# A change to a kernel

A Trainium2 kernel in raw Bass for eight cores. Each change is traced through the code before it is run; then its result is given, and at the end why.

## The inputs

From the reference program:

~~~python
D_MODEL = 1024
BATCH = 16
SEQ = 2048
DEPTH = 1
HEAD_DIM = 64
HEADS_PER_GROUP = 4
DILATION_GROUPS = ((128, 1), (512, 4), (2048, 16))
N_ATT_GROUPS = len(DILATION_GROUPS)
N_ATT_HEADS = N_ATT_GROUPS * HEADS_PER_GROUP
ATT_WIDTH = N_ATT_HEADS * HEAD_DIM
ATT_OUT_WIDTH = HEADS_PER_GROUP * HEAD_DIM
BLOCK = 128
POOL_WINDOWS = (2, 4, 8, 16)
N_POOL_GROUPS = len(POOL_WINDOWS)
POOL_WIDTH = D_MODEL
POOL_GROUP_WIDTH = POOL_WIDTH // N_POOL_GROUPS
IN_WIDTH = 3 * ATT_WIDTH + POOL_WIDTH + 2 * D_MODEL
D_FF = -(-8 * D_MODEL // (3 * 256)) * 256
N_ADA = 6
DEEPNORM_ALPHA = (2.0 * DEPTH) ** 0.25
DEEPNORM_BETA = (8.0 * DEPTH) ** -0.25
LN_EPS = 1e-5
kernel_name = "hybrid_dilated_attn_pool_deepnorm_adaln"
def setup_inputs(seed: int = 0) -> dict:
    key = jax.random.key(seed)
    ks = jax.random.split(key, 20)
    f32 = jnp.float32
    nrm = lambda k, shape, s: jax.random.normal(k, shape, f32) * s
    w_in = nrm(ks[3], (DEPTH, D_MODEL, IN_WIDTH), D_MODEL ** -0.5)
    w_in = w_in.at[:, :, 2 * ATT_WIDTH:3 * ATT_WIDTH].multiply(DEEPNORM_BETA)
    return {
        "x": nrm(ks[0], (BATCH, SEQ, D_MODEL), 1.0),
        "c": nrm(ks[1], (BATCH, D_MODEL), 1.0),
        "w_ada": nrm(ks[2], (DEPTH, D_MODEL, N_ADA * D_MODEL), 0.5 * D_MODEL ** -0.5),
        "b_ada": nrm(ks[4], (DEPTH, N_ADA * D_MODEL), 0.02),
        "w_in": w_in,
        "w_branch_att": nrm(ks[5], (DEPTH, ATT_OUT_WIDTH, D_MODEL), ATT_OUT_WIDTH ** -0.5),
        "w_pool_group": nrm(ks[6], (DEPTH, N_POOL_GROUPS, POOL_GROUP_WIDTH, POOL_GROUP_WIDTH), POOL_GROUP_WIDTH ** -0.5),
        "pool_scale": 1.0 + nrm(ks[7], (DEPTH, POOL_WIDTH), 0.1),
        "w_branch_pool": nrm(ks[8], (DEPTH, POOL_WIDTH, D_MODEL), POOL_WIDTH ** -0.5),
        "w_out": nrm(ks[9], (DEPTH, D_MODEL, D_MODEL), DEEPNORM_BETA * D_MODEL ** -0.5),
        "ln1_g": 1.0 + nrm(ks[10], (DEPTH, D_MODEL), 0.02),
        "ln1_b": nrm(ks[11], (DEPTH, D_MODEL), 0.02),
        "w_gate": nrm(ks[12], (DEPTH, D_MODEL, D_FF), D_MODEL ** -0.5),
        "w_up": nrm(ks[13], (DEPTH, D_MODEL, D_FF), D_MODEL ** -0.5),
        "w_down": nrm(ks[14], (DEPTH, D_FF, D_MODEL), DEEPNORM_BETA * D_FF ** -0.5),
        "ln2_g": 1.0 + nrm(ks[15], (DEPTH, D_MODEL), 0.02),
        "ln2_b": nrm(ks[16], (DEPTH, D_MODEL), 0.02),
    }
~~~

## The kernel

This version passes the check below. Parts that the changes do not touch are left out, as marked.

~~~python
import contextlib
import math
from collections import namedtuple
import numpy as np
import concourse.bass as bass
import concourse.mybir as mybir
from concourse.ap import AP
from concourse.bass_utils import run_bass_kernel_spmd
F32 = mybir.dt.float32
BF16 = mybir.dt.bfloat16
ALU = mybir.AluOpType
AF = mybir.ActivationFunctionType
P = 128
D = 1024
KC = 8
S = 2048
HALF = 1024
NB = 2
N_CORES = 8
DFF = 2816
NFC = 22
ALPHA = 2.0 ** 0.25
LN_EPS = 1e-5
DIL = (1, 4, 16)
NBLK = (16, 4, 1)
POOL_W = (2, 4, 8, 16)
NW = 6
FGROUPS = ((0, 6), (6, 14), (14, 22))
Turn = namedtuple("Turn", "bank full free extra taken")
Load = namedtuple("Load", "slot landed")
def alibi_slopes_np(n):
    def pow2(m):
        start = 2.0 ** (-8.0 / m)
        return [start ** (i + 1) for i in range(m)]
    if math.log2(n).is_integer():
        s = pow2(n)
    else:
        c = 2 ** math.floor(math.log2(n))
        s = pow2(c) + pow2(2 * c)[0::2][: n - c]
    return np.array(sorted(s, reverse=True), dtype=np.float32)
# ... lines 41 to 65 left out
def alternate(units, fills, per):
    out = []
    for u in units:
        out += u
        for _ in range(per):
            if fills:
                out += fills.pop(0)
    return out
def spread(fill, n):
    out = []
    done = 0
    for i in range(n):
        upto = (len(fill) * (i + 1) + n - 1) // n
        out.append(fill[done:upto])
        done = upto
    return out
class WorkOrder:
    def __init__(self):
        self.steps = []
        self.wide = []
        self.halved = []
        self.sums = []
        self.n_units = 0
        fills = []
        for b in range(NB):
            fills = self.sequence(b, fills)
        for f in fills:
            self.put(f)
    def put(self, steps):
        for s in steps:
            if s[0] == "feed":
                self.feed(*s[1:])
            elif s[0] == "paired":
                self.paired(*s[1:])
            elif s[0] == "visit_all":
                while self.wide:
                    self.visit(self.wide, 1)
                for queue in (self.halved, self.sums):
                    if queue:
                        self.visit(queue, len(queue))
            elif s[0] == "visit_to":
                while len(self.wide) > s[1]:
                    self.visit(self.wide, 1)
            else:
                self.steps.append(s)
    def unit(self):
        self.n_units += 1
        return (self.n_units - 1) % 7
    def feed(self, key, m, c0, w, halved):
        queue, step = self.halved if halved else self.wide, ("feed", key, m, c0, w, self.unit())
        self.steps.append(step)
        queue.append((step, halved, m == 0, m == KC - 1))
        if halved and len(queue) > 5:
            self.visit(queue, 3)
        while not halved and len(queue) > 2:
            self.visit(queue, 1)
    def paired(self, key, m, c0, w, halved):
        self.steps.append(("square", key, m, c0, w, self.unit()))
        if m % 2 == 0:
            self.even = self.steps[-1]
            while len(self.wide) > 1:
                self.visit(self.wide, 1)
            return
        queue, step = self.sums if halved else self.wide, ("pair", key, m // 2, c0, w, self.unit(), self.even, self.steps[-1])
        self.steps.append(step)
        queue.append((step, halved, m == 1, m == KC - 1))
        if halved and len(queue) > 2:
            self.visit(queue, 2)
    def visit(self, queue, n):
        self.steps.append(("stat", tuple(queue.pop(0) for _ in range(n))))
    def run(self, units, fills=None, per=1):
        self.put(alternate(units, fills or [], per))
    def qk_units(self, b, ph):
        return [[("qk", b, ph, tt, mc)] for tt in range(4) for mc in range(2)]
    def v_units(self, b, g):
        return [[("v", b, g, pr)] for pr in range(8)]
    def pool_units(self, b, hf, g):
        proj = [[("pp", b, hf, g, gi)] for gi in range(4)]
        band = [[("band", b, hf, g, cc, tq)] for cc in range(2) for tq in range(2)]
        return proj, band
    def sequence(self, b, fills):
# ... lines 147 to 167 left out
        for ph in range(5):
# ... lines 169 to 181 left out
            for i, f in enumerate(fill):
                merged.append(f)
                merged += extra[len(extra) * i // 8:len(extra) * (i + 1) // 8]
            dealt += spread(merged, 4)
        pj, bd = zip(*[self.pool_units(b, 0, g) for g in range(4)])
# ... lines 187 to 194 left out
        if b > 0:
            for i in range(2):
                late = spread(fills[4 * i:4 * i + 4] if i == 0 else fills[4:], len(dealt[i]))
                dealt[i] = [f for j, f_ in enumerate(dealt[i]) for f in [f_] + late[j]]
        self.attention(b, dealt + tail)
# ... lines 200 to 205 left out
    def pooled(self, pj, bd):
        out = [[u] for u in pj[0]]
        for g in range(1, 4):
            out += [[p, d] for p, d in zip(pj[g], bd[g - 1])]
        return out
# ... lines 211 to 234 left out
    def merge_units(self, b, hf):
        g = [[("gate", b, hf, m, tt)] for m in range(KC) for tt in range(2)]
        c = [[("close", b, hf, m, tt)] for m in range(KC) for tt in range(2)]
        return [g[0], g[1] + c[0] + c[1]] + [g[i] + c[i] for i in range(2, 16)]
    def mix_units(self, b, hf, tt):
        out = []
        for m in range(KC):
            u = [("wo", b, hf, tt, m)]
            if tt == 1 and m < 2:
                u.append(("visit_to", 1 - m))
            if tt == 1 and m == 1:
                u.append(("mom", (b, hf, 1, 0), 0, 512))
            out.append(u + [("paired" if tt == 0 else "feed", (b, hf, 1, tt), m, tt * 512, 512, tt == 1)])
        return out
    def norm1_units(self, b, hf, tt):
        key = (b, hf, 1, tt)
        cen = [("cen", key, m, tt * 512, 512, tt) for m in range(KC)]
        fin = [[("scl", key, m, tt * 512, 512, tt), ("h2", b, hf, m, tt)] for m in range(KC)]
        out = [[cen[0]]]
        for m in range(KC):
            if m + 1 < KC:
                out.append([cen[m + 1]])
            out.append(fin[m])
        return out
    def norm2_units(self, b, hf, part, c0, w, si, lead=1):
        key = (b, hf, 2, part)
        cen = [("cen", key, m, c0, w, si) for m in range(KC)]
        out = [[cen[m]] for m in range(lead - 1)]
        for m in range(KC + 1):
            one = []
            if m > 0:
                one.append(("out", key, m - 1, c0, w))
            if m + lead <= KC:
                one.append(cen[m + lead - 1])
            out.append(one)
            if m < KC:
                out.append([("scl", key, m, c0, w, si)])
        return out
    def early_x(self, b):
        out = []
        for m in range(0, KC, 2):
            out += [[("xearly", b, m)], [("xearly", b, m + 1)]]
            out += [[("hcv", b, m + i, tt)] for i in range(2) for tt in range(4)]
        return out
    def up_block(self, b, hf, tt, before):
        for kk in range(KC):
            self.put([s for f in before.get(kk, []) for s in f])
            if kk < KC - 2:
                self.put([("upk", b, hf, tt, kk)])
        self.put([("upend", b, hf, tt)] + [("up", b, hf, 0, fl, tt) for fl in range(3)])
    def half(self, b, hf, fills):
        last = b == NB - 1 and hf == 1
        mom = lambda nrm, part, si, w=512: ("mom", (b, hf, nrm, part), si, w)
        rstd = lambda nrm, part, si, w=512: ("rstd", (b, hf, nrm, part), si, w)
        if hf == 1:
            pj, bd = zip(*[self.pool_units(b, 1, g) for g in range(4)])
            self.run([f for u in self.pooled(pj, bd) for f in u] + bd[3], fills, 1)
        merge = self.merge_units(b, hf)
        while fills:
            self.put(merge.pop(0))
            for f in fills[:2]:
# ... lines 296 to 302 left out
        self.run(mix1[:3])
        self.put([rstd(1, 0, 0)])
        self.put(na.pop(0))
        self.run(mix1[3:8], na, 2)
        x1 = [[("x1", b, hf, m, tt)] for tt in range(2) for m in range(KC)]
        bg = []
        for fg, (f0, f1) in enumerate(FGROUPS[:-1] if last else FGROUPS):
            nf = f1 - f0
            if fg == 0:
                self.up_block(b, hf, 0, {3: na + [[("visit_all",)]], 5: [[mom(1, 1, 1)], [rstd(1, 1, 1)]]})
                self.run([[("up", b, hf, 0, 3 + i, 0)] for i in range(3)], nb_, 4)
                self.up_block(b, hf, 1, {3: nb_})
                bg = x1
                self.run([[("up", b, hf, 0, 3 + i, 1)] for i in range(3)], bg, 3)
                while len(bg) > 4:
                    self.put(bg.pop(0))
            else:
                self.run([[("up", b, hf, fg, fl + i, tt)] for fl in range(0, nf, 2) for tt in range(2) for i in range(2)], bg, 1)
            if fg < len(FGROUPS) - 1:
                self.run([[("down", b, hf, fg, 2 * m2 + mi, tt * 512, 512)]
                          for m2 in range(4) for mi in range(2) for tt in range(2)], bg, 1)
                if fg == 0 and hf == 1 and b + 1 < NB:
                    bg = self.early_x(b + 1)
                if fg == 0 and last:
                    bg = [[("late_w", q)] for i in range(4) for q in (i, 4 + i)]
            elif not last:
                while bg:
                    self.put(bg.pop(0))
                bg = self.norm2_units(b, hf, 0, 0, 512, 0)
                for tt in range(2):
                    for m in range(KC):
                        self.put([("down", b, hf, fg, m, tt * 512, 512), ("paired", (b, hf, 2, tt), m, tt * 512, 512, True)])
                        if tt == 1 and m == 2:
                            self.put([mom(2, 0, 0)])
                        if tt == 1 and m == 3:
                            self.put([rstd(2, 0, 0)])
                        if tt == 1 and m >= 5:
                            self.put(bg.pop(0))
        if last:
            return self.closing(b, hf, bg)
        return ([[]] * 4 + [[("visit_all",)], [mom(2, 1, 1)], [rstd(2, 1, 1)]] + bg
                + self.norm2_units(b, hf, 1, 512, 512, 1))
    def closing(self, b, hf, bg):
        fg = len(FGROUPS) - 1
        nf = FGROUPS[fg][1] - FGROUPS[fg][0]
        mom = lambda part, si, w: ("mom", (b, hf, 2, part), si, w)
        rstd = lambda part, si, w: ("rstd", (b, hf, 2, part), si, w)
        self.run([[("up", b, hf, fg, fl, 0)] for fl in range(nf)], bg, 1)
        while bg:
            self.put(bg.pop(0))
        for m in range(KC):
            self.put([("down", b, hf, fg, m, 0, 512), ("paired", (b, hf, 2, 0), m, 0, 512, True)])
        up = [[("up", b, hf, fg, fl, 1)] for fl in range(nf)]
        self.put(up[0] + up[1] + [("visit_all",), mom(0, 0, 512)])
        self.put(up[2] + [rstd(0, 0, 512)])
        bg = self.norm2_units(b, hf, 0, 0, 512, 0)
        self.run(up[3:], bg, 2)
        self.put([("lnset",)])
        down = lambda m, q: ("down", b, hf, fg, m, 512 + 256 * q, 256)
        fed = lambda m, q: ("feed", (b, hf, 2, 1 + q), m, 512 + 256 * q, 256, False)
        self.put([("downa", down(m, 0)) for m in range(3)])
        for m in range(KC):
            self.put([down(m, 0), fed(m, 0)])
            if bg:
                self.put(bg.pop(0))
        for m in range(KC):
            self.put([down(m, 1)])
            if m == 0:
                self.put([("visit_all",), mom(1, 1, 256)])
            self.put([fed(m, 1)])
            if m == 0:
                self.put([rstd(1, 1, 256)])
                bg = self.norm2_units(b, hf, 1, 512, 256, 1, 5)
            elif m > 1:
                for f in bg[:2]:
                    self.put(f)
                bg = bg[2:]
        self.put([("visit_all",), mom(2, 0, 256)])
        for f in bg[:3]:
            self.put(f)
        self.put([rstd(2, 0, 256)])
        return bg[3:] + self.norm2_units(b, hf, 2, 768, 256, 0, 5)
class Counts:
    def __init__(self, steps):
        self.steps = steps
        self.value = {}
        self.taker = {}
        self.before = {}
        self.bank = {}
        self.load = {}
        self.loads_behind = {}
        self.buffer_free = {}
        self.out_flag = {}
        self.begun = {s[1]: 6 for s in steps if s[0] == "downa"}
        self.gate_place = {}
        self.gate_before = {}
        self.total = {}
        self.place = {s: i for i, s in enumerate(steps)}
        self.count_flags()
        self.count_banks()
        self.count_loads()
    def up_by(self, flag, step, n=1):
        self.total[flag] = self.total.get(flag, 0) + n
        self.value[flag, step] = self.total[flag]
    def count_flags(self):
        swap = 0
        cen, scl, n_out = {}, {}, 0
        ups = []
        for s in self.steps:
            k = s[0]
            if k == "feed" and cast_by_pool(s):
                self.up_by("cast", s)
            if k == "hmod":
                self.up_by("h_act" if s[2] % 2 == 0 else "h_dve", s)
            elif k == "hcv":
                self.up_by("h_dve", s)
            elif k in ("scale1", "ex", "att", "close", "feed", "square", "h2", "x1", "foldprep"):
                self.up_by(k, s)
            elif k in ("rden", "pair", "keysum"):
                self.up_by(k, s, 2)
            elif k == "scale2":
                self.up_by("scale2", s, 6)
            elif k == "mom":
                self.before[s] = cen.get(s[2], 0)
                self.up_by("mean", s)
                self.up_by("msq", s)
            elif k == "rstd":
                self.before[s] = scl.get(s[2], 0)
                self.up_by("lnvar", s)
                self.up_by("rstd", s)
            elif k == "cen":
                self.up_by("cen", s)
                cen[s[5]] = self.value["cen", s]
            elif k == "scl":
                self.up_by("scl", s)
                scl[s[5]] = self.value["scl", s]
            elif k == "out":
                self.up_by("out", s)
                self.up_by(("do", n_out % 8), s, 16)
                self.out_flag[s] = n_out % 8
                n_out += 1
            elif k == "up":
                ups.append(s)
                self.gate_place[s] = len(ups) % 4
                same = len(ups) > 4 and ups[-5][1:3] == s[1:3]
                self.gate_before[s] = (ups[-5], 1) if same else (("close", s[1], s[2], KC - 1, 1), 0)
            if k == "pp" and s[2] == 0 and s[4] == 3:
                self.up_by("uh", s)
            if (k == "qk" and s[2] == 0) or (k == "v" and s[2] == 0) or k == "pp" or (k == "band" and (s[2] == 1 or s[3] < 2)):
                swap ^= 1
                self.taker[s] = "act" if swap else "dve"
# ... lines 454 to 458 left out
                self.taker[s] = "act" if s[2] < 2 and s[3] % 2 == 0 else "dve"
            if k == "band" and s[2] == 0 and s[5] == 0:
                self.taker[s] = "dve"
    def count_banks(self):
        one = {"mod": 1, "qk": 1, "v": 1, "sc": 2, "pv": 1, "fold": 1, "pp": 1, "band": 1, "gate": 3, "close": 1,
               "wo": 1, "down": 1, "up": 2}
        filled, taken, extra = [0] * 8, [0] * 8, [None] * 8
        held = [False] * 8
        at = 0
        def fill(name, takings, hold=False):
            nonlocal at
            while held[at]:
                at = (at + 1) % 8
            bk = at
            at = (at + 1) % 8
            held[bk] = hold
            filled[bk] += 1
            free = taken[bk]
            taken[bk] += takings
            self.bank[name] = Turn(bk, filled[bk], free, extra[bk], taken[bk])
            extra[bk] = None
            return bk
        moment = {}
        seen = {}
        for s in self.steps:
            if s[0] == "mom":
                moment[s[1]] = s
        for s in self.steps:
            k = s[0]
            if k == "upk" and s[4] == 0:
                for fl in range(3):
                    for j in range(2):
                        fill((("up", s[1], s[2], 0, fl, s[3]), j), 1)
            elif k == "downa":
                fill((s[1], 0), 1)
            elif k == "stat":
                for fed, halved, first, last in s[1]:
                    key = fed[1]
                    if first and halved:
                        bk = fill((key, 0), 1, True)
                        extra[bk] = ("mean", self.value["mean", moment[key]])
                    elif first:
                        bk = fill((key, 0), 0, True)
                        extra[bk] = ("msq", self.value["msq", moment[key]])
                        fill((key, 1), 1, True)
                    end = ("full", (key, 0 if halved else 1)) if last else None
                if end is None:
                    self.up_by("stat", s)
                    end = ("stat", s)
                for fed, _, _, _ in s[1]:
                    seen[fed[5]] = end
            elif k in ("feed", "square"):
                self.buffer_free[s] = seen.get(s[5])
            elif k == "pair":
                self.buffer_free[s] = seen.get(s[5])
                for sq in s[6:]:
                    seen[sq[5]] = ("pair", s)
            elif k == "rstd":
                held[self.bank[s[1], 0].bank] = False
                if (s[1], 1) in self.bank:
                    held[self.bank[s[1], 1].bank] = False
            elif k in one and (s, 0) not in self.bank:
                for j in range(one[k]):
                    fill((s, j), 1)
        self.banks_filled = filled
    def done(self, step):
        n = 0
        while (step, n + 1) in self.bank:
            n += 1
        return self.bank[step, n]
    @staticmethod
    def weights(s):
        k = s[0]
        if k == "mod":
            return [("ada", s[1])]
        if k == "qk":
            return [("qk", s[1], s[2])]
        if k == "v":
            return [("v", s[1], s[2])]
        if k == "pp":
            return [("pi", s[1], s[2], s[3])]
        if k == "fold":
# ... lines 541 to 543 left out
        if k == "wo":
            return [("wo", s[1], s[2], s[4] // 2)]
        if k == "up" and not (s[1] == NB - 1 and s[2] == 1 and s[3] == len(FGROUPS) - 1):
            return [(n, s[1], s[2], (FGROUPS[s[3]][0] + s[4]) // 2) for n in ("wg", "wu")]
        if k == "upk" and s[4] == 0:
# ... lines 549 to 554 left out
    def count_loads(self):
        wanted, until = [], {}
        for s in self.steps:
            for w in self.weights(s):
                if w not in until:
                    wanted.append(w)
                until[w] = s
# ... lines 562 to 564 left out
        for w in wanted:
            ends.setdefault(until[w], []).append(w)
        free, landed, held_by = list(range(NW)), [0] * NW, [None] * NW
        self.slot_after = {}
        nxt = 0
        def issue(place):
            nonlocal nxt
            while free and nxt < len(wanted):
                sl, w = free.pop(0), wanted[nxt]
                landed[sl] += 16
                self.load[w] = Load(sl, landed[sl])
                self.slot_after[w] = held_by[sl]
                held_by[sl] = w
                self.loads_behind.setdefault(place, []).append(w)
                nxt += 1
        issue(-1)
        for i, s in enumerate(self.steps):
            for w in ends.get(s, ()):
                free.append(self.load[w].slot)
            issue(i)
class Lane:
    def __init__(self, engine):
        self.engine = engine
        self.passed = {}
    def wait_ge(self, flag, value):
        if value > self.passed.get(flag.name, 0):
            self.engine.wait_ge(flag, value)
            self.passed[flag.name] = value
class Chip:
    def __init__(self, nc, es):
        self.nc = nc
        self.es = es
        self.dram()
        self.memory()
        self.flags()
    def sb(self, name, shape, dt):
        return self.es.enter_context(self.nc.sbuf_tensor(name, shape, dt))
    def flag(self, name):
        return self.es.enter_context(self.nc.semaphore(name))
    def dram(self):
        nc = self.nc
        def din(name, shape):
            return nc.dram_tensor(name, shape, F32, kind="ExternalInput").ap()
        self.xT = din("xT", [NB, D, S])
        self.cT = din("cT", [P, KC, NB])
        self.w_ada = din("w_ada", [24, P, KC, 256])
        self.b_adaT = din("b_adaT", [P, 48])
# ... lines 612 to 628 left out
        self.outT = nc.dram_tensor("outT", [NB, D, S], F32, kind="ExternalOutput").ap()
        self.wfold = nc.dram_tensor("wfold", [4, P, KC, 256], BF16, kind="Internal").ap()
    def memory(self):
# ... lines 632 to 661 left out
        self.st_t = sb("st_t", [P, 5, 512], F32)
# ... lines 663 to 666 left out
        self.psum = [self.es.enter_context(self.nc.psum_tensor(f"ps{i}", [P, 512], F32)) for i in range(8)]
    def flags(self):
# ... lines 669 to 695 left out
        self.merged_ready = f("merged_ready")
        self.fed = f("stat_fed")
        self.cast_ready = f("cast_ready")
        self.square_ready = f("square_ready")
        self.pair_ready = f("pair_ready")
        self.stat_seen = f("stat_seen")
        self.msq_ready = f("mean_square_ready")
        self.mean_ready = f("mean_ready")
        self.lnvar_ready = f("log_var_ready")
        self.rstd_ready = f("rstd_ready")
        self.cen_done = f("centred")
        self.scl_done = f("scaled")
        self.h2_ready = f("h2_ready")
        self.x1_done = f("x1_done")
        self.out_ready = f("out_ready")
    def part(self, t, width, off, dims, p0=0, n=P):
        return AP(t.tensor, t.offset + p0 * width + off, [[width, n]] + [list(d) for d in dims])
    def t1(self, off, dims):
        return self.part(self.T1[:], 8192, off, dims)
    def t2(self, off, dims, p0=0, n=P):
        return self.part(self.T2[:], 8192, off, dims, p0, n)
    def t3(self, off, dims):
        return self.part(self.T3[:], 8192, off, dims)
    def t3f(self, off, dims):
        return self.part(self.T3f, 4096, off, dims)
    def t4(self, off, dims):
        return self.part(self.T4[:], 4096, off, dims)
    def t4b(self, off, dims):
        return self.part(self.T4b, 8192, off, dims)
    def sg(self, off, n):
        return self.part(self.sg_t[:], 2048, off, [[1, n]])
    def ps(self, bk, off, dims, p0=0, n=P):
        return self.part(self.psum[bk][:], 512, off, dims, p0, n)
    def y(self, m, c0, w):
        return self.t1(m * 1024 + c0, [[1, w]])
    def h2(self, kk, tt):
        return self.t2(kk * 1024 + tt * 512, [[1, 512]])
    def act(self, fl, c0, w):
        return self.t4b(fl * 1024 + c0, [[1, w]])
    def w(self, slot, kk, c0, n):
        return self.wring[:, slot, kk * 256 + c0:kk * 256 + c0 + n]
    def w_late(self, q, kk, c0, n):
        return self.hT[:, q, kk * 256 + c0:kk * 256 + c0 + n]
    def probs(self, e, pr, rel, dims):
        if e == 0:
            return self.t3(4096 + (pr % 8) * 512 + rel, dims)
        return self.t4b(4096 + (pr % 8) * 512 + rel, dims)
    def keysum(self, e, pr, j, n):
        return self.part(self.t12b, 4096, e * 1024 + (pr % 4) * 256 + j * 128, [[1, 128 * n]])
    def stat_buf(self, buf, j, w):
        if buf < 3:
            return self.ybs_t[:, 2 * buf + j, 0:w]
        return self.t12b[:, buf - 3, 512 * j:512 * j + w]
    def stat_wide(self, buf):
        if buf < 3:
            return self.ybs_f[:, buf, :]
        return self.t12_t[:, buf - 3, :]
    def x_stage(self, tt, m):
        if tt < 2:
            return self.t1(tt * 4096 + m * 512, [[1, 512]])
        if tt == 2:
            return self.t4(m * 512, [[1, 512]])
        return self.sg_t[:, m, :] if m < 4 else self.t12_t[:, m - 4, :]
    def pool_map(self, ec, g, c0, n):
        return self.part(self.ybs_t[:], 3072, ec * 1024 + g * 256 + c0, [[1, n]])
def tok_slice(g, gb):
    d, nb = DIL[g], NBLK[g]
    r, n = gb // nb, gb % nb
    start = r + d * 128 * n
    return slice(start, start + d * 127 + 1, d)
def block_widths(g, pr):
    nb = NBLK[g]
    return [256 if ((2 * pr + j) % nb) < nb - 1 else 128 for j in range(2)]
def is_late(s):
    return s[1] == NB - 1 and s[2] == 1 and s[3] == len(FGROUPS) - 1
def cast_by_pool(s):
    return s[1][2] == 2
def is_block(s):
    return s[3] == 0 and s[4] < 3
def tensor_engine(nc, m, c, steps):
    pe = Lane(nc.tensor)
    def opened(name):
        t = c.bank[name]
        pe.wait_ge(m.taken[t.bank], t.free)
        if t.extra:
            pe.wait_ge({"mean": m.mean_ready, "msq": m.msq_ready}[t.extra[0]], t.extra[1])
        return t
    def landed(w):
        pe.wait_ge(m.w_landed[c.load[w].slot], c.load[w].landed)
        return c.load[w].slot
    def in_sbuf(name):
        t = c.bank[name]
        pe.wait_ge(m.taken[t.bank], t.taken)
    def h_ready(b, tt):
        if b == 0:
            pe.wait_ge(m.h_act, 4 * (tt + 1))
            pe.wait_ge(m.h_dve, 4 * (tt + 1))
        else:
            pe.wait_ge(m.h_dve, c.value["h_dve", ("hcv", b, KC - 1, tt)])
    def product(out, pairs):
        for i, (lhsT, rhs) in enumerate(pairs):
            ins = nc.tensor.matmul(out, lhsT, rhs, start=(i == 0), stop=(i == len(pairs) - 1))
        return ins
    for s in steps:
# ... lines 800 to 945 left out
        elif k == "stat":
            for fed, halved, first, last in s[1]:
                key, w, buf = fed[1], fed[4], fed[5]
                if fed[0] == "pair":
                    pe.wait_ge(m.pair_ready, c.value["pair", fed])
                else:
                    pe.wait_ge(m.fed, c.value["feed", fed])
                    if cast_by_pool(fed):
                        pe.wait_ge(m.cast_ready, c.value["cast", fed])
                ts = [c.bank[key, 0]] if halved else [c.bank[key, 0], c.bank[key, 1]]
                if first:
# ... lines 957 to 1003 left out
        elif k in ("down", "downa"):
# ... lines 1005 to 1019 left out
def scalar_engine(nc, m, c, steps):
    act = Lane(nc.scalar)
    def filled(name):
        t = c.bank[name]
        act.wait_ge(m.full[t.bank], t.full)
        return t
    def buffer_free(s):
        end = c.buffer_free[s]
        if end and end[0] == "stat":
            act.wait_ge(m.stat_seen, c.value["stat", end[1]])
        elif end and end[0] == "pair":
            act.wait_ge(m.pair_ready, c.value["pair", end[1]])
        elif end:
            act.wait_ge(m.full[c.bank[end[1]].bank], c.bank[end[1]].full)
    act.wait_ge(m.c0_landed, 32)
    nc.scalar.activation(m.scT_t[:], m.cT_t[:], AF.Silu).then_inc(m.cond_ready, 1)
    for s in steps:
# ... lines 1037 to 1047 left out
        elif k == "qk" and c.taker[s] == "act":
# ... lines 1049 to 1052 left out
            else:
                nc.scalar.copy(dst, src).then_inc(m.taken[t.bank], 1)
        elif k == "v" and c.taker[s] == "act":
            t = filled((s, 0))
            nc.scalar.copy(m.t3(s[3] * 512, [[1, 512]]), m.psum[t.bank][:, :]).then_inc(m.taken[t.bank], 1)
        elif k == "ex":
            _, b, ph, pr, e = s
# ... lines 1060 to 1067 left out
        elif k == "pv" and c.taker[s] == "act":
            _, b, ph, pr = s
            t = filled((s, 0))
            for n in (0, 2):
                if b > 0:
                    o = out_step(c, b - 1, 1, (ph % 2) * 4 + n + pr // 4, (256 * pr) % 1024)
                    act.wait_ge(m.out_landed[c.out_flag[o]], c.value[("do", c.out_flag[o]), o])
            nc.scalar.copy(m.t1((ph % 2) * 4096 + 256 * pr, [[2048, 2], [1, 256]]),
                           m.ps(t.bank, 0, [[256, 2], [1, 256]])).then_inc(m.taken[t.bank], 1)
        elif k == "rden":
# ... lines 1078 to 1085 left out
        elif k == "fold":
            _, m2, q = s
            t = filled((s, 0))
            if m2 >= 2:
                act.wait_ge(m.fold_landed[m2 % 2], 16)
            nc.scalar.copy(m.u_t[:, m2 % 2, 2 * q:2 * q + 2, :],
                           m.psum[t.bank][:, :].rearrange("p (a c) -> p a c", c=256)).then_inc(m.taken[t.bank], 1)
        elif k == "pp":
            _, b, hf, g, gi = s
            t = c.bank[s, 0]
            if c.taker[s] == "act":
                filled((s, 0))
                act.wait_ge(m.fold_landed[g % 2], 32)
                nc.scalar.copy(m.u_t[:, g % 2, 1 + 2 * gi:3 + 2 * gi, :],
                               m.psum[t.bank][:, :].rearrange("p (a c) -> p a c", c=256)).then_inc(m.taken[t.bank], 1)
            if hf == 0 and gi == 3:
                act.wait_ge(m.taken[t.bank], t.taken)
                nc.scalar.copy(m.uh_t[:, g, :], m.u_t[:, g % 2, 8, :]).then_inc(m.uh_ready, 1)
        elif k == "band" and c.taker[s] == "act":
            _, b, hf, g, cc, tq = s
# ... lines 1106 to 1108 left out
        elif k == "gate":
            _, b, hf, mo, tt = s
            si = 2 * tt
            if mo > 0:
                t = c.bank[("gate", b, hf, mo - 1, tt), 2]
# ... lines 1114 to 1117 left out
            t = filled((s, 0))
            nc.scalar.activation(m.sg_t[:, si, :], m.psum[t.bank][:, :], AF.Sigmoid).then_inc(m.taken[t.bank], 1)
            if mo > 0:
                t = c.bank[("close", b, hf, mo - 1, tt), 0]
                act.wait_ge(m.taken[t.bank], t.taken)
            t = filled((s, 1))
            nc.scalar.activation(m.sg_t[:, si + 1, :], m.psum[t.bank][:, :], AF.Sigmoid).then_inc(m.taken[t.bank], 1)
        elif k == "feed":
            _, key, mo, c0, w, buf = s
            t = c.bank[y_step(key, mo, c0, w), 0]
            act.wait_ge(m.taken[t.bank], t.taken)
            buffer_free(s)
            if not cast_by_pool(s):
                nc.scalar.copy(m.stat_buf(buf, 0, w), m.y(mo, c0, w))
            nc.scalar.activation(m.stat_buf(buf, 1, w), m.y(mo, c0, w), AF.Square).then_inc(m.fed, 1)
        elif k == "square":
            _, key, mo, c0, w, buf = s
            t = c.bank[y_step(key, mo, c0, w), 0]
            act.wait_ge(m.taken[t.bank], t.taken)
            buffer_free(s)
            nc.scalar.activation(m.stat_wide(buf), m.y(mo, c0, w), AF.Square).then_inc(m.square_ready, 1)
        elif k == "mom":
            _, key, si, w = s
            mean = 2 + 2 * si
            act.wait_ge(m.cen_done, c.before[s])
            act.wait_ge(m.rstd_ready, c.value["rstd", ("rstd",) + s[1:]] - 1)
            if (key, 1) in c.bank:
                filled((key, 1))
                t = filled((key, 0))
                nc.scalar.copy(m.st_t[:, mean, 0:w], m.psum[t.bank][:, 0:w]).then_inc(m.mean_ready, 1)
                nc.scalar.activation(m.st_t[:, 0, 0:w], m.psum[t.bank][:, 0:w], AF.Square).then_inc(m.msq_ready, 1)
            else:
                t = filled((key, 0))
                nc.scalar.activation(m.st_t[64:128, 0, :], m.psum[t.bank][0:64, :], AF.Square).then_inc(m.msq_ready, 1)
                nc.scalar.copy(m.st_t[0:64, mean, :], m.psum[t.bank][0:64, :])
                nc.scalar.copy(m.st_t[64:128, mean, :], m.psum[t.bank][0:64, :]).then_inc(m.mean_ready, 1)
        elif k == "rstd":
            _, key, si, w = s
            out = 1 + 2 * si
            wide = (key, 1) in c.bank
            t = c.bank[key, 1 if wide else 0]
            act.wait_ge(m.ones_ready, 3)
            act.wait_ge(m.taken[t.bank], t.taken)
            var = m.st_t[:, 0, 0:w] if wide else m.st_t[64:128, 0, :]
            eps = m.eps_t[:, 0:1] if wide else m.eps_t[64:128, 0:1]
            nc.scalar.activation(var, var, AF.Ln, bias=eps).then_inc(m.lnvar_ready, 1)
            act.wait_ge(m.lnvar_ready, c.value["lnvar", s])
            act.wait_ge(m.scl_done, c.before[s])
            if wide:
                nc.scalar.activation(m.st_t[:, out, 0:w], var, AF.Exp, scale=-0.5).then_inc(m.rstd_ready, 1)
            else:
                nc.scalar.activation(m.st_t[0:64, out, :], var, AF.Exp, scale=-0.5)
                nc.scalar.activation(m.st_t[64:128, out, :], var, AF.Exp, scale=-0.5).then_inc(m.rstd_ready, 1)
        elif k == "h2":
            _, b, hf, mo, tt = s
# ... lines 1173 to 1198 left out
def vector_engine(nc, m, c, steps):
    dve = Lane(nc.vector)
    def filled(name):
        t = c.bank[name]
        dve.wait_ge(m.full[t.bank], t.full)
        return t
    def in_sbuf(name):
        t = c.bank[name]
        dve.wait_ge(m.taken[t.bank], t.taken)
    nc.vector.memset(m.onesm[:], 1.0 / D).then_inc(m.ones_ready, 1)
    nc.vector.memset(m.ones_t[:], 1.0).then_inc(m.ones_ready, 1)
    nc.vector.memset(m.eps_t[:], LN_EPS / (ALPHA * ALPHA)).then_inc(m.ones_ready, 1)
    for s in steps:
        k = s[0]
        if k == "mod":
            t = filled((s, 0))
            j0 = 2 * s[1]
            dve.wait_ge(m.c0_landed, 32)
            nc.vector.tensor_tensor(
                m.modT[:, j0:j0 + 2, :], m.psum[t.bank][:, 0:4].rearrange("p (j b) -> p j b", b=NB),
                m.badaT_t[:, j0:j0 + 2].unsqueeze(2).broadcast_to([P, 2, NB]), ALU.add).then_inc(m.taken[t.bank], 1)
        elif k == "scale1":
            i = s[1]
            in_sbuf((("mod", 4 + i), 0))
            in_sbuf((("mod", i), 0))
            nc.vector.tensor_scalar(m.A1[:, 2 * i:2 * i + 2, :], m.modT[:, 8 + 2 * i:10 + 2 * i, :], 1.0, None,
                                    ALU.add).then_inc(m.scale1_ready, 1)
        elif k == "hmod" and s[2] % 2 == 1:
            _, tt, mo = s
            dve.wait_ge(m.x_landed[tt][mo // 4], 16)
            dve.wait_ge(m.scale1_ready, mo // 2 + 1)
            nc.vector.tensor_scalar(m.hT[:, mo, tt * 512:tt * 512 + 512], m.x_stage(tt, mo), m.A1[:, mo, 0:1],
                                    m.modT[:, mo, 0:1], ALU.mult, ALU.add).then_inc(m.h_dve, 1)
        elif k == "hcv":
# ... lines 1233 to 1235 left out
            dve.wait_ge(m.next_x_landed[q], 16 * (mo // 2 + 1))
            nc.vector.tensor_scalar(m.hT[:, mo, tt * 512:tt * 512 + 512], m.t3f(q * 2048 + tt * 512, [[1, 512]]),
                                    m.A1[:, mo, b:b + 1], m.modT[:, mo, b:b + 1], ALU.mult, ALU.add).then_inc(m.h_dve, 1)
        elif k == "qk" and c.taker[s] == "dve":
            t = filled((s, 0))
            src, dst = qk_places(m, s, t.bank)
            if s[4] == 0:
                nc.vector.tensor_scalar(dst, src, 0.125, None, ALU.mult).then_inc(m.taken[t.bank], 1)
            else:
                nc.vector.tensor_copy(dst, src).then_inc(m.taken[t.bank], 1)
        elif k == "v" and c.taker[s] == "dve":
            t = filled((s, 0))
            nc.vector.tensor_copy(m.t3(s[3] * 512, [[1, 512]]), m.psum[t.bank][:, :]).then_inc(m.taken[t.bank], 1)
        elif k == "sc":
            _, b, ph, pr = s
# ... lines 1251 to 1267 left out
        elif k == "pv" and c.taker[s] == "dve":
# ... lines 1269 to 1285 left out
            else:
                dst = m.t1(o + 2 * pr, [[2048, 2], [1, 2], [16, 128]])
                src = m.ps(t.bank, 0, [[256, 2], [128, 2], [1, 128]])
            nc.vector.tensor_tensor(dst, src, dst, ALU.add).then_inc(m.taken[t.bank], 1)
        elif k == "att":
            _, b, hp, q = s
            dve.wait_ge(m.rden_ready, c.value["rden", ("rden", b, hp, q)])
            in_sbuf((("pv", b, 4 + hp, 7), 0))
            nc.vector.tensor_tensor(
                m.attT[:, hp, q * 512:q * 512 + 512], m.t1(hp * 4096 + q * 512, [[1, 512]]),
                m.t1(hp * 4096 + 2048 + q * 512, [[1, 512]]), ALU.mult).then_inc(m.att_ready, 1)
        elif k == "foldprep":
            dve.wait_ge(m.pg_landed, 16)
            dve.wait_ge(m.c1_landed, 64)
            for ec in range(2):
                for g in range(4):
                    ins = nc.vector.tensor_scalar(m.pool_map(ec, g, 0, 256), m.sg(ec * 1024 + g * 256, 256),
                                                  m.prm[:, 4, 2 * g + ec:2 * g + ec + 1], None, ALU.mult)
            ins.then_inc(m.pg_ready, 1)
        elif k == "pp" and c.taker[s] == "dve":
# ... lines 1306 to 1308 left out
            for gg in (g - 2, g + 2):
                if 0 <= gg < 4 and (hf == 1 or gg < g):
                    dve.wait_ge(m.uh_ready, c.value["uh", ("pp", b, 0, gg, 3)])
            nc.vector.tensor_copy(m.u_t[:, g % 2, 1 + 2 * gi:3 + 2 * gi, :],
                                  m.psum[t.bank][:, :].rearrange("p (a c) -> p a c", c=256)).then_inc(m.taken[t.bank], 1)
        elif k == "band" and c.taker[s] == "dve":
# ... lines 1315 to 1317 left out
            if hf == 0 and tq == 0:
                dve.wait_ge(m.c1_landed, 64)
                nc.vector.tensor_scalar(m.t2(o + 16, [[1, 496]]), m.psum[t.bank][:, 16:512], 1.0 / POOL_W[g], None, ALU.mult)
                nc.vector.tensor_tensor(m.t2(o, [[1, 16]]), m.psum[t.bank][:, 0:16], m.corr_t[:, g, :],
                                        ALU.mult).then_inc(m.taken[t.bank], 1)
            else:
                nc.vector.tensor_scalar(m.t2(o, [[1, 512]]), m.psum[t.bank][:, :], 1.0 / POOL_W[g], None,
                                        ALU.mult).then_inc(m.taken[t.bank], 1)
        elif k == "scale2":
            for it in range(8, 24):
                in_sbuf((("mod", it), 0))
            dve.wait_ge(m.c1_landed, 64)
            v = nc.vector
            v.tensor_scalar(m.A2[:], m.modT[:, 32:40, :], 1.0, None, ALU.add).then_inc(m.scale2_ready, 1)
            dve.wait_ge(m.scale2_ready, 1)
            v.tensor_tensor(m.G2[:], m.A2[:], m.prm[:, 0, :].unsqueeze(2).broadcast_to([P, KC, NB]),
                            ALU.mult).then_inc(m.scale2_ready, 1)
            v.tensor_tensor(m.B2[:], m.A2[:], m.prm[:, 1, :].unsqueeze(2).broadcast_to([P, KC, NB]),
                            ALU.mult).then_inc(m.scale2_ready, 1)
            dve.wait_ge(m.scale2_ready, 3)
# ... lines 1338 to 1340 left out
        elif k == "gate":
# ... lines 1342 to 1346 left out
            t = filled((s, 2))
            nc.vector.tensor_tensor(m.t12_t[:, 2 * tt, :], m.psum[t.bank][:, :], m.sg_t[:, 2 * tt, :],
                                    ALU.mult).then_inc(m.taken[t.bank], 1)
        elif k == "close":
# ... lines 1351 to 1353 left out
            t = filled((s, 0))
            nc.vector.tensor_tensor(m.t12_t[:, 2 * tt + 1, :], m.psum[t.bank][:, :], m.sg_t[:, 2 * tt + 1, :],
                                    ALU.mult).then_inc(m.taken[t.bank], 1)
            in_sbuf((("gate",) + s[1:], 2))
            in_sbuf((s, 0))
            nc.vector.tensor_tensor(m.t3(mo * 1024 + tt * 512, [[1, 512]]), m.t12_t[:, 2 * tt, :],
                                    m.t12_t[:, 2 * tt + 1, :], ALU.add).then_inc(m.merged_ready, 1)
        elif k in ("wo", "down"):
            if k == "wo":
                _, b, hf, tt, mo = s
                gi, c0, w = 0, tt * 512, 512
                dve.wait_ge(m.xin_landed[mo], 16 * (2 * b + hf + 1))
            else:
                _, b, hf, fg, mo, c0, w = s
                gi = 1
                if fg == 0:
                    dve.wait_ge(m.x1_done, c.value["x1", ("x1", b, hf, mo, c0 // 512)])
                else:
                    in_sbuf((("down", b, hf, fg - 1, mo, c0 // 512 * 512, 512), 0))
            dve.wait_ge(m.scale2_ready, 6)
            t = filled((s, 0))
            nc.vector.scalar_tensor_tensor(m.y(mo, c0, w), m.psum[t.bank][:, 0:w], m.GA[:, gi, mo, b:b + 1], m.y(mo, c0, w),
                                           ALU.mult, ALU.add).then_inc(m.taken[t.bank], 1)
        elif k == "rstd":
            _, key, si, w = s
            wide = (key, 1) in c.bank
            dve.wait_ge(m.msq_ready, c.value["msq", ("mom",) + s[1:]])
            t = filled((key, 1 if wide else 0))
            var = m.st_t[:, 0, 0:w] if wide else m.st_t[64:128, 0, :]
            src = m.psum[t.bank][:, 0:w] if wide else m.psum[t.bank][64:128, :]
            nc.vector.tensor_tensor(var, src, var, ALU.subtract).then_inc(m.taken[t.bank], 1)
        elif k == "cen":
            _, key, mo, c0, w, si = s
            in_sbuf((y_step(key, mo, c0, w), 0))
            dve.wait_ge(m.mean_ready, c.value["mean", ("mom", key, si, w)])
            y = m.y(mo, c0, w)
            nc.vector.tensor_tensor(y, y, m.st_t[:, 2 + 2 * si, 0:w], ALU.subtract).then_inc(m.cen_done, 1)
        elif k == "scl":
            _, key, mo, c0, w, si = s
            dve.wait_ge(m.cen_done, c.value["cen", ("cen",) + s[1:]])
            dve.wait_ge(m.rstd_ready, c.value["rstd", ("rstd", key, si, w)])
            y = m.y(mo, c0, w)
            nc.vector.tensor_tensor(y, y, m.st_t[:, 1 + 2 * si, 0:w], ALU.mult).then_inc(m.scl_done, 1)
        elif k == "up":
            _, b, hf, fg, fl, tt = s
            t = c.bank[s, 0]
            dve.wait_ge(m.taken[t.bank], t.taken)
            t = filled((s, 1))
            nc.vector.tensor_tensor(m.act(fl, tt * 512, 512), m.psum[t.bank][:, :], m.sg_t[:, c.gate_place[s], :],
                                    ALU.mult).then_inc(m.taken[t.bank], 1)
def pool_engine(nc, m, c, steps):
    pool = Lane(nc.gpsimd)
    source = {"ada": m.w_ada, "qk": m.w_qk, "v": m.w_v, "pi": m.w_pi, "bp": m.w_bp, "ga": m.w_ga, "gb": m.w_gb,
              "fo": m.wfold, "wo": m.w_out, "wg": m.w_gate, "wu": m.w_up}
    def load(w):
        sl = c.load[w].slot
        if c.slot_after[w]:
            t = c.done(c.until[c.slot_after[w]])
            pool.wait_ge(m.full[t.bank], t.full)
        if w in (("qk", 0, 1), ("ada", 8)):
            for hh in range(2):
# ... lines 1415 to 1425 left out
    for i, s in enumerate(steps):
# ... lines 1427 to 1429 left out
        elif s[0] == "late_w":
            q = s[1]
            t = c.bank[("gate", NB - 1, 1, KC - 1, 1), 1]
            pool.wait_ge(m.full[t.bank], t.full)
            src = (m.w_gate, m.w_up)[q // 4][FGROUPS[-1][0] // 2 + q % 4]
# ... lines 1435 to 1481 left out
    sp.engine.dma_start(out=m.cT_t[:], in_=m.cT).then_inc(m.c0_landed, 16)
    sp.engine.dma_start(out=m.badaT_t[:], in_=m.b_adaT).then_inc(m.c0_landed, 16)
# ... lines 1484 to 1547 left out
def qk_places(m, s, bk):
    _, b, ph, tt, mc = s
    o = (ph % 2) * 4096 + mc * 2048
    if ph < 2:
        return m.psum[bk][:, :], m.t2(o + 512 * tt, [[1, 512]])
    if ph < 4:
        return m.ps(bk, 0, [[1, 4], [4, 128]]), m.t2(o + 128 * tt, [[512, 4], [1, 128]])
    return m.ps(bk, 0, [[1, 16], [16, 32]]), m.t2(o + 32 * tt, [[128, 16], [1, 32]])
def out_step(c, b, hf, mo, c0):
    for s in (("out", (b, hf, 2, 0), mo, 0, 512), ("out", (b, hf, 2, 1), mo, 512, 512)):
        if s[3] <= c0 < s[3] + s[4]:
            return s
    raise KeyError((b, hf, mo, c0))
def y_step(key, mo, c0, w):
    b, hf, nrm, part = key
    if nrm == 1:
        return ("wo", b, hf, part, mo)
    return ("down", b, hf, len(FGROUPS) - 1, mo, c0, w)
def last_up(b, hf):
    pb, ph = (b, 0) if hf else (b - 1, 1)
    fg = len(FGROUPS) - 1
    return ("up", pb, ph, fg, FGROUPS[fg][1] - FGROUPS[fg][0] - 1, 1)
def build_program():
    nc = bass.Bass("TRN2", target_bir_lowering=False)
    with contextlib.ExitStack() as es:
        m = Chip(nc, es)
        steps = WorkOrder().steps
        c = Counts(steps)
        sync_engine(nc, m, c, steps)
        pool_engine(nc, m, c, steps)
        tensor_engine(nc, m, c, steps)
        scalar_engine(nc, m, c, steps)
        vector_engine(nc, m, c, steps)
    return nc
_NC_CACHE = {}
def _get_nc():
    if 0 not in _NC_CACHE:
        _NC_CACHE[0] = build_program()
    return _NC_CACHE[0]
# ... lines 1587 to 1592 left out
    def blocks(w):
        n = w.shape[1] // 256
        return w.reshape(w.shape[0] // P, P, n, 256).transpose(2, 1, 0, 3)
# ... lines 1596 to 1622 left out
def kernel(**inputs):
    nc = _get_nc()
    in_maps = make_in_maps(inputs)
    res = run_bass_kernel_spmd(nc, in_maps, core_ids=list(range(N_CORES)))
    out = np.empty((NB * N_CORES, S, D), np.float32)
    for i in range(N_CORES):
        out[NB * i:NB * (i + 1)] = np.asarray(res.results[i]["outT"]).transpose(0, 2, 1)
    return out
~~~

## The check

Each version is built for the chip and then run in the instruction-level simulator with its race detector on. The run must end, and the outputs must be finite and agree with the reference within bounds. A version can fail by a data race, a semaphore race, a deadlock, NaN or inf, wrong values, a read of memory that it has not written, or a refusal by the build. The simulator fills memory that was never written with NaN and refuses most reads of bytes that still belong to an earlier tile.

## Change 1, to the kernel above

~~~diff
--- before.py
+++ after.py
@@ -117,7 +117,7 @@
         queue.append((step, halved, m == 0, m == KC - 1))
         if halved and len(queue) > 5:
             self.visit(queue, 3)
-        while not halved and len(queue) > 2:
+        while not halved and len(queue) > (3 if w == 256 else 2):
             self.visit(queue, 1)
     def paired(self, key, m, c0, w, halved):
         self.steps.append(("square", key, m, c0, w, self.unit()))
@@ -369,19 +369,25 @@
             self.put([down(m, 1)])
             if m == 0:
                 self.put([("visit_all",), mom(1, 1, 256)])
-            self.put([fed(m, 1)])
-            if m == 0:
-                self.put([rstd(1, 1, 256)])
-                bg = self.norm2_units(b, hf, 1, 512, 256, 1, 5)
-            elif m > 1:
+                bg = self.norm2_units(b, hf, 1, 512, 256, 1, 4)
                 for f in bg[:2]:
                     self.put(f)
-                bg = bg[2:]
+                self.put([rstd(1, 1, 256)])
+                for f in bg[2:4]:
+                    self.put(f)
+                bg = bg[4:]
+            self.put([fed(m, 1)])
+            if m == 1:
+                self.put([("free", (b, hf, 2, 1))])
+            if m > 0:
+                for f in bg[:3]:
+                    self.put(f)
+                bg = bg[3:]
+        for f in bg:
+            self.put(f)
         self.put([("visit_all",), mom(2, 0, 256)])
-        for f in bg[:3]:
-            self.put(f)
         self.put([rstd(2, 0, 256)])
-        return bg[3:] + self.norm2_units(b, hf, 2, 768, 256, 0, 5)
+        return self.norm2_units(b, hf, 2, 768, 256, 0, 5)
 class Counts:
     def __init__(self, steps):
         self.steps = steps
@@ -480,6 +486,7 @@
             return bk
         moment = {}
         seen = {}
+        kept = [s[1] for s in self.steps if s[0] == "free"]
         for s in self.steps:
             if s[0] == "mom":
                 moment[s[1]] = s
@@ -513,7 +520,7 @@
                 self.buffer_free[s] = seen.get(s[5])
                 for sq in s[6:]:
                     seen[sq[5]] = ("pair", s)
-            elif k == "rstd":
+            elif k == "free" or k == "rstd" and s[1] not in kept:
                 held[self.bank[s[1], 0].bank] = False
                 if (s[1], 1) in self.bank:
                     held[self.bank[s[1], 1].bank] = False
@@ -769,7 +776,7 @@
 def is_late(s):
     return s[1] == NB - 1 and s[2] == 1 and s[3] == len(FGROUPS) - 1
 def cast_by_pool(s):
-    return s[1][2] == 2
+    return s[1][2:] == (2, 1)
 def is_block(s):
     return s[3] == 0 and s[4] < 3
 def tensor_engine(nc, m, c, steps):
@@ -1144,8 +1151,12 @@
             if (key, 1) in c.bank:
                 filled((key, 1))
                 t = filled((key, 0))
-                nc.scalar.copy(m.st_t[:, mean, 0:w], m.psum[t.bank][:, 0:w]).then_inc(m.mean_ready, 1)
-                nc.scalar.activation(m.st_t[:, 0, 0:w], m.psum[t.bank][:, 0:w], AF.Square).then_inc(m.msq_ready, 1)
+                if key[3] == 2:
+                    nc.scalar.activation(m.st_t[:, 0, 0:w], m.psum[t.bank][:, 0:w], AF.Square).then_inc(m.msq_ready, 1)
+                    nc.scalar.copy(m.st_t[:, mean, 0:w], m.psum[t.bank][:, 0:w]).then_inc(m.mean_ready, 1)
+                else:
+                    nc.scalar.copy(m.st_t[:, mean, 0:w], m.psum[t.bank][:, 0:w]).then_inc(m.mean_ready, 1)
+                    nc.scalar.activation(m.st_t[:, 0, 0:w], m.psum[t.bank][:, 0:w], AF.Square).then_inc(m.msq_ready, 1)
             else:
                 t = filled((key, 0))
                 nc.scalar.activation(m.st_t[64:128, 0, :], m.psum[t.bank][0:64, :], AF.Square).then_inc(m.msq_ready, 1)
~~~

### Trace

1. The diff, hunk by hunk.
   - `feed`: the wide queue drains above 3 entries when `w == 256`, else above 2. This moves "stat" steps and their bank fills.
   - `closing`: centring units of part 1 with lead 4. Two go before `rstd(1, 1, 256)` and two after it, all ahead of `fed(0, 1)`. A new `("free", key)` step follows `fed(1, 1)`, then three units run per trip.
   - `count_banks`: part 1's two held banks are released at "free", no longer at "rstd".
   - `cast_by_pool`: only keys ending `(2, 1)`. Part 2's casts move to ScalarE.
   - `mom`: for part 2, Square comes before copy, so `msq_ready` precedes `mean_ready`.

2. Is every unit issued exactly once? `norm2_units` with lead 4 gives cen0, cen1, cen2, then [cen3], [scl0], [out0, cen4], [scl1], and so on to [out7]: 3 + 9 + 8 = 20 lists. `bg[:2]` is cen0 and cen1, `bg[2:4]` is cen2 and cen3, and 16 lists remain.
   - Trip m=0 emits none of these. Trip m=1 emits scl0, out0+cen4, scl1. Trips 1 to 6 at three each cover all 16 (the sixth has one), and trip 7 finds none.
   - cen7 sits with out3, before scl7. The leftover loop is empty, and the returned list now starts at part 2's cen0. Nothing is lost or doubled.

3. Does any wait form a circle at m=0? Step order: `down(0,1)`, the flushed stats of part 1, mom, cen0, cen1, rstd, cen2, cen3, `fed(0,1)`.
   - ScalarE: `mom` waits for `full` of both moment banks. TensorE fills them from stats whose feeds are earlier ScalarE steps.
   - VectorE: cen0 waits `mean_ready`, raised by that `mom`. VectorE's rstd waits `msq_ready` and `full`.
   - ScalarE's rstd waits `taken` from VectorE's subtract, which follows only cen0 and cen1, and those need only `mom`.
   - `fed(0,1)` waits for the `taken` of `down(0,1)`, an earlier VectorE step. At m=1, scl0 waits `rstd_ready`, already behind `fed(0,1)` in ScalarE order.
   Every edge points to an earlier step, so no cycle appears.

4. Do the centring writes hit a pending reader? cen writes y columns 512 to 767; `fed(·,1)` reads 768 to 1023. The readers of part 1's y are ScalarE's Square and Pool's cast. The mean needs `full`, and TensorE's stat first waits `m.fed` and, for part 1, `m.cast_ready`. Both readers are thus ordered before `mean_ready`.

5. Banks. Let the three `downa` banks be x, x+1, x+2 (mod 8). Part 0's single held bank was released at its rstd.
   - down(3,0) takes x+3. At `fed(3,0)` the queue holds 4, so the first stat fills x+4 and x+5, held. down(4..7,0) take x+6, x+7, x, x+1.
   - down(0,1) takes x+2 and down(1,1) takes x+3 (x+4 and x+5 still held). "free" comes after `fed(1,1)`.
   - down(2,1) takes x+4, the squared-mean source `(key,0)`. It had 0 takings, so its guard is `extra` = ("msq", value of mom 1). Part 1 keeps copy before Square, and ScalarE is strict FIFO, so reaching `msq_ready` stands behind both reads of that bank.
   - down(3,1) takes x+5, guarded by `taken` from VectorE's subtract, earlier in step order than down(3,1).
   - At `fed(3,1)` part 2's stats take x+6 and x+7. down(4..7,1) take x to x+3, each behind its `taken` count.
   Each `free` value is read from the same `taken` list that the new order builds, so it follows the moves.

6. Does part 2's Square-first order expose `(key,0)`? `extra` there is "msq", which would pass while the copy still reads. That matters only to a later filler of x+6. After `mom(2, 0, 256)` come rstd, cen, scl and out. None is in `one`, and none is a stat or downa. No later fill exists.
   - In the pair itself, Square writes `st_t[:, 0]` and copy writes `st_t[:, 2]`. VectorE's subtract waits `msq_ready` and reads bank `(key,1)`, different from the bank the copy reads. The PSUM page of the Trainium skill makes same-bank access the hazard; these are x+6 and x+7.
   - cen of part 2 waits `mean_ready`, raised by the copy. The two semaphores each count one per mom in either order.

7. Is `st_t` reused too early? `mom` waits `rstd_ready` at its own value minus 1, so part 1's Exp has finished before part 2's Square writes row 0. Row 2 waits `cen_done` at part 0's last cen (`si` 0). Row 4 for part 1 waits on the previous `si` 1 cens. Row 1 for part 2 waits `scl_done` of part 0. The dictionaries in `count_flags` are built from the new order.

8. Feed buffers. Unit numbers step by 7 and the number of feeds is unchanged. At most 4 are queued, so the user seven back has been visited and `seen` holds its end.
   - In part 2 ScalarE now writes `stat_buf(buf, 0, w)`, which Pool may have written for part 1. `buffer_free` waits `stat_seen`, or `full` of the last stat. TensorE raised that after waiting `cast_ready`, so Pool's write and TensorE's read both precede the new copy.
   - The copy's completion: `fed` is raised by the Square behind it. ScalarE's queue is strict FIFO as the skill's ScalarE/PSUM pages state, and the halved feeds of norm 1 use the same pair.

9. Is the cast count consistent? `count_flags` raises "cast" and `stat` waits on it under the same predicate; feeds with part 2 skip both. Pool's issuing line is left out. If it uses `cast_by_pool` it agrees; no printed line contradicts that.

10. The new "free" tuple. `put` appends it. `count_flags` and `weights` test `s[0]`, and steps such as `("lnset",)` already fall through. It names `(b,hf,2,1)`, whose two banks were filled in part 1's first stat, so `self.bank[s[1], 0]` exists. `kept` holds only that key, so other halves still release at rstd. Placement indices come from the same list throughout.

11. "out" handling on ScalarE and the SP queue is partly left out. The order of outs is unchanged (part 1 m=0..7, then part 2), so `n_out % 8` is unchanged. out0 is after scl0 in step order.

12. Weighing. No fault was met. The riskiest access is down(2,1) reusing bank x+4 under a "msq" guard, closed by the retained copy-then-Square order for parts other than 2. For part 2 the reversed order is closed by the lack of any later fill. The residual doubt is the unseen Pool and out lines. The forecast is a pass.

Verdict before the run: it passes the check (chance of passing: 88 in 100).

### Result

The version passed the check. It also gave the right result on a Trainium2 chip.

## Why change 1 passed

A near version failed with a data race:

~~~text
PsumBankConflict: PSUM bank conflict (core 0): DVE READ(ps0) and the earlier Activation READ(ps0) both use PSUM bank 0, partitions 0-31, and nothing orders them: the earlier instruction is Activation instruction #1266 and engine DVE is only synchronized with Activation instructions through #1265.
Prior Instruction I-17752 : ACT Activation out=[dt.float32@st_t_set:[[2560, 128], [1, 256]]] in=[dt.float32@ps0_set:[[512, 128], [1, 256]], 0, 1, 0] func=ActivationFunctionType.Square  update:S[mean_square_ready]++1
[cut]
~~~

From that version to this one (the hunks that bear on the fault; one other is left out):

~~~diff
--- before.py
+++ after.py
@@ -387,9 +387,6 @@
             self.put(f)
         self.put([("visit_all",), mom(2, 0, 256)])
-        bg = self.norm2_units(b, hf, 2, 768, 256, 0, 5)
-        for f in bg[:2]:
-            self.put(f)
         self.put([rstd(2, 0, 256)])
-        return bg[2:]
+        return self.norm2_units(b, hf, 2, 768, 256, 0, 5)
 class Counts:
     def __init__(self, steps):
@@ -782,6 +778,4 @@
 def cast_by_pool(s):
     return s[1][2:] == (2, 1)
-def mean_in_bank(key):
-    return key == (NB - 1, 1, 2, 2)
 def is_block(s):
     return s[3] == 0 and s[4] < 3
@@ -1158,7 +1152,10 @@
                 filled((key, 1))
                 t = filled((key, 0))
-                if not mean_in_bank(key):
+                if key[3] == 2:
+                    nc.scalar.activation(m.st_t[:, 0, 0:w], m.psum[t.bank][:, 0:w], AF.Square).then_inc(m.msq_ready, 1)
                     nc.scalar.copy(m.st_t[:, mean, 0:w], m.psum[t.bank][:, 0:w]).then_inc(m.mean_ready, 1)
-                nc.scalar.activation(m.st_t[:, 0, 0:w], m.psum[t.bank][:, 0:w], AF.Square).then_inc(m.msq_ready, 1)
+                else:
+                    nc.scalar.copy(m.st_t[:, mean, 0:w], m.psum[t.bank][:, 0:w]).then_inc(m.mean_ready, 1)
+                    nc.scalar.activation(m.st_t[:, 0, 0:w], m.psum[t.bank][:, 0:w], AF.Square).then_inc(m.msq_ready, 1)
             else:
                 t = filled((key, 0))
@@ -1400,12 +1397,7 @@
             _, key, mo, c0, w, si = s
             in_sbuf((y_step(key, mo, c0, w), 0))
+            dve.wait_ge(m.mean_ready, c.value["mean", ("mom", key, si, w)])
             y = m.y(mo, c0, w)
-            if mean_in_bank(key):
-                filled((key, 1))
-                mean = m.psum[filled((key, 0)).bank][:, 0:w]
-            else:
-                dve.wait_ge(m.mean_ready, c.value["mean", ("mom", key, si, w)])
-                mean = m.st_t[:, 2 + 2 * si, 0:w]
-            nc.vector.tensor_tensor(y, y, mean, ALU.subtract).then_inc(m.cen_done, 1)
+            nc.vector.tensor_tensor(y, y, m.st_t[:, 2 + 2 * si, 0:w], ALU.subtract).then_inc(m.cen_done, 1)
         elif k == "scl":
             _, key, mo, c0, w, si = s
~~~

The delicate place is bank `(key, 0)` of part 2, which ScalarE reads twice in `mom`, by Square and by copy. VectorE must stay off that bank while either read runs. It does: `cen` subtracts `m.st_t[:, 2 + 2 * si, 0:w]`, an SBUF row, after `dve.wait_ge(m.mean_ready, ...)`, which the copy raises. VectorE's own PSUM read in `rstd` is of `(key, 1)`, a different bank.

The near version shows what this prevents. Under `mean_in_bank` it dropped the copy, and `cen` read `m.psum[filled((key, 0)).bank]` behind `in_sbuf` and `full` waits, none of which follows the Square. `bg[:2]` also put two centring steps before `rstd`, ahead of VectorE's `msq_ready` wait. The message pairs an Activation Square that updates `mean_square_ready` with a DVE read of ps0, VectorE being synchronized only through #1265. The DVE instruction is cut off; it is likely the first `cen`.

The rule comes from the message and from the Trainium skill's PSUM page: two engines may not touch one bank and quadrant together, even when both only read.

Part 1's bank is reused by a later `down` behind `msq_ready`; keeping copy before Square there puts both reads ahead of that count.

The trace in hindsight. The forecast was right. Step 6 decided it: it keeps VectorE's subtract on `(key,1)`, has `cen` wait `mean_ready`, and finds no later fill of part 2's banks. Step 5 covers part 1's reuse; its bank walk from x to x+7 and step 2's 20 lists recount correctly.

Step 8 is false in "as the skill's ScalarE/PSUM pages state": the strict FIFO statement stands on the PSUM and TensorE pages, and the ScalarE activation pages do not make it. The conclusion stands. Its "Unit numbers step by 7" is also wrong in wording: `(self.n_units - 1) % 7` rises by one and repeats every seven, which is what its argument uses.

Step 3 is false in "already behind `fed(0,1)` in ScalarE order": by its own step order `rstd` comes before `fed(0,1)`. The edge still points to an earlier step, so no cycle arises.

Steps 9 and 11 rested on left-out lines, the Pool cast and the "out" handling. The simulator and chip runs settle both doubts for this version.

To carry over. When a change reorders or removes the ScalarE reads of a PSUM bank and quadrant, check every VectorE read and every refill of that bank and quadrant for a wait that lies behind the last of those reads, because a `full` wait orders only against the producer and what the producer had waited for.
